# Feed-forward start order, first partial-product copies and bias-table load pacing in the six-stage hybrid kernel

A Trainium2 kernel in raw Bass, reviewed for correctness before it was run.

## The reference

~~~python
import math
import jax, jax.numpy as jnp
from jax import lax
import numpy as np
D_MODEL = 1024
BATCH = 1
SEQ = 512
DEPTH = 2
EPS = 1e-6
D_FF = 2816
GLA_HEADS = 4
GLA_DK = 128
GLA_DV = 256
GLA_GATE_RANK = 16
GLA_GATE_TAU = 16.0
GLA_CHUNK = 64
GLA_QK = GLA_HEADS * GLA_DK
GLA_V = GLA_HEADS * GLA_DV
SSD_HEADS = 16
SSD_HEADDIM = 64
SSD_STATE = 128
SSD_GROUPS = 2
SSD_CONV = 4
SSD_CHUNK = 128
SSD_INNER = SSD_HEADS * SSD_HEADDIM
SSD_BC = SSD_GROUPS * SSD_STATE
SSD_CONV_CH = SSD_INNER + 2 * SSD_BC
HY_IN_SIZES = (GLA_QK, GLA_QK, GLA_V, GLA_V, GLA_GATE_RANK, SSD_INNER, SSD_CONV_CH, SSD_HEADS)
HY_IN_WIDTH = 2 * GLA_QK + 2 * GLA_V + GLA_GATE_RANK + SSD_INNER + SSD_CONV_CH + SSD_HEADS
MIX_WIDTH = GLA_V + SSD_INNER
DSA_HEADS = 16
DSA_Q_RANK = 256
DSA_LATENT = 128
DSA_VDIM = 64
IDX_HEADS = 16
IDX_DIM = 64
TOPK_MAX = 256
Q_BLOCK = 128
REL_BUCKETS = 32
REL_MAX_DIST = 128
kernel_name = 'hybrid_gla_ssd_dsa_macaron'
def rmsnorm(x, g):
    xf = x.astype(jnp.float32)
    y = xf * lax.rsqrt(jnp.mean(xf * xf, axis=-1, keepdims=True) + EPS)
    return (y * g.astype(jnp.float32)).astype(x.dtype)
def layernorm(x, g, b):
    xf = x.astype(jnp.float32)
    mu = jnp.mean(xf, axis=-1, keepdims=True)
    var = jnp.mean(jnp.square(xf - mu), axis=-1, keepdims=True)
    y = (xf - mu) * lax.rsqrt(var + EPS)
    return (y * g.astype(jnp.float32) + b.astype(jnp.float32)).astype(x.dtype)
def swiglu(h, wg, wu, wd):
    return (jax.nn.silu(h @ wg) * (h @ wu)) @ wd
def split_cols(t, sizes):
    idx = np.cumsum(np.array(sizes))[:-1].tolist()
    return jnp.split(t, idx, axis=-1)
def to_chunks(t, c):
    b, s = t.shape[0], t.shape[1]
    return jnp.moveaxis(t.reshape(b, s // c, c, *t.shape[2:]), 1, 0)
def from_chunks(t):
    t = jnp.moveaxis(t, 0, 1)
    return t.reshape(t.shape[0], t.shape[1] * t.shape[2], *t.shape[3:])
def causal_depthwise_conv(x, w, b):
    k, ch = w.shape
    y = lax.conv_general_dilated(x, w.reshape(k, 1, ch).astype(x.dtype), window_strides=(1,),
                                 padding=[(k - 1, 0)], dimension_numbers=('NWC', 'WIO', 'NWC'),
                                 feature_group_count=ch)
    return y + b.astype(x.dtype)
def gla_chunked(q, k, v, log_a):
    bsz, _, h, dk = q.shape
    dv = v.shape[-1]
    c = GLA_CHUNK
    mask = jnp.tril(jnp.ones((c, c), dtype=bool))[None, :, :, None, None]
    def step(state, inp):
        qc, kc, vc, gc = [t.astype(jnp.float32) for t in inp]
        b = jnp.cumsum(gc, axis=1)
        o_inter = jnp.einsum('bihk,bhkv->bihv', qc * jnp.exp(b), state)
        diff = b[:, :, None] - b[:, None]
        decay = jnp.exp(jnp.where(mask, diff, -jnp.inf))
        attn = jnp.einsum('bijhk,bjhk->bijh', qc[:, :, None] * decay, kc)
        o_intra = jnp.einsum('bijh,bjhv->bihv', attn, vc)
        b_last = b[:, -1]
        k_dec = kc * jnp.exp(b_last[:, None] - b)
        state = state * jnp.exp(b_last)[..., None] + jnp.einsum('bjhk,bjhv->bhkv', k_dec, vc)
        return state, o_inter + o_intra
    state0 = jnp.zeros((bsz, h, dk, dv), jnp.float32)
    _, o = lax.scan(step, state0, (to_chunks(q, c), to_chunks(k, c), to_chunks(v, c), to_chunks(log_a, c)))
    return from_chunks(o).astype(v.dtype)
def ssd_chunked(x, dt, a, bm, cm):
    bsz, _, h, p = x.shape
    n = bm.shape[-1]
    rep = h // bm.shape[2]
    c = SSD_CHUNK
    mask = jnp.tril(jnp.ones((c, c), dtype=bool))[None, :, :, None]
    def step(state, inp):
        xc, dtc, bc, cc = [t.astype(jnp.float32) for t in inp]
        bc = jnp.repeat(bc, rep, axis=2)
        cc = jnp.repeat(cc, rep, axis=2)
        acum = jnp.cumsum(dtc * a.astype(jnp.float32), axis=1)
        diff = acum[:, :, None] - acum[:, None]
        seg = jnp.exp(jnp.where(mask, diff, -jnp.inf))
        xdt = xc * dtc[..., None]
        scores = jnp.einsum('bihn,bjhn->bijh', cc, bc) * seg
        y_intra = jnp.einsum('bijh,bjhp->bihp', scores, xdt)
        y_inter = jnp.einsum('bihn,bhpn->bihp', cc * jnp.exp(acum)[..., None], state)
        a_last = acum[:, -1]
        w = jnp.exp(a_last[:, None] - acum)[..., None]
        state = state * jnp.exp(a_last)[..., None, None] + jnp.einsum('bjhn,bjhp->bhpn', bc * w, xdt)
        return state, y_intra + y_inter
    state0 = jnp.zeros((bsz, h, p, n), jnp.float32)
    _, y = lax.scan(step, state0, (to_chunks(x, c), to_chunks(dt, c), to_chunks(bm, c), to_chunks(cm, c)))
    return from_chunks(y).astype(x.dtype)
def gla_ssd_mixer(h, w_in, gla_w_gate2, gla_b_gate, gla_norm_g, ssd_conv_w, ssd_conv_b,
                  ssd_dt_bias, ssd_a_log, ssd_d, ssd_norm_g, w_out):
    bsz, s, _ = h.shape
    q, k, v, r, g_lr, z, xbc, dt = split_cols(h @ w_in, HY_IN_SIZES)
    q = q.reshape(bsz, s, GLA_HEADS, GLA_DK) * (GLA_DK ** -0.5)
    k = k.reshape(bsz, s, GLA_HEADS, GLA_DK)
    v = v.reshape(bsz, s, GLA_HEADS, GLA_DV)
    log_a = jax.nn.log_sigmoid((g_lr @ gla_w_gate2 + gla_b_gate).astype(jnp.float32)) / GLA_GATE_TAU
    o_gla = gla_chunked(q, k, v, log_a.reshape(bsz, s, GLA_HEADS, GLA_DK))
    o_gla = rmsnorm(o_gla, gla_norm_g.reshape(GLA_HEADS, GLA_DV)).reshape(bsz, s, GLA_V)
    o_gla = o_gla * jax.nn.silu(r)
    xbc = jax.nn.silu(causal_depthwise_conv(xbc, ssd_conv_w, ssd_conv_b))
    xs, bm, cm = split_cols(xbc, (SSD_INNER, SSD_BC, SSD_BC))
    xs = xs.reshape(bsz, s, SSD_HEADS, SSD_HEADDIM)
    dt = jax.nn.softplus((dt + ssd_dt_bias).astype(jnp.float32))
    a = -jnp.exp(ssd_a_log.astype(jnp.float32))
    y = ssd_chunked(xs, dt, a, bm.reshape(bsz, s, SSD_GROUPS, SSD_STATE), cm.reshape(bsz, s, SSD_GROUPS, SSD_STATE))
    y = (y + ssd_d[:, None].astype(y.dtype) * xs).reshape(bsz, s, SSD_INNER) * jax.nn.silu(z)
    y = rmsnorm(y.reshape(bsz, s, SSD_GROUPS, SSD_INNER // SSD_GROUPS),
                ssd_norm_g.reshape(SSD_GROUPS, SSD_INNER // SSD_GROUPS)).reshape(bsz, s, SSD_INNER)
    return jnp.concatenate([o_gla, y], axis=-1) @ w_out
def t5_bucket(rel):
    max_exact = REL_BUCKETS // 2
    relf = jnp.maximum(rel, 1).astype(jnp.float32)
    large = max_exact + (jnp.log(relf / max_exact) / math.log(REL_MAX_DIST / max_exact)
                         * (REL_BUCKETS - max_exact)).astype(jnp.int32)
    large = jnp.minimum(large, REL_BUCKETS - 1)
    return jnp.where(rel < max_exact, rel, large)
def dsa_mixer(h, w_dq, q_norm_g, w_uq, w_dkv, kv_norm_g, w_uv, w_o,
              idx_w_q, idx_w_k, idx_ln_g, idx_ln_b, idx_w_w, rel_bias):
    bsz, s, _ = h.shape
    q_lat = rmsnorm(h @ w_dq, q_norm_g)
    q = (q_lat @ w_uq).reshape(bsz, s, DSA_HEADS, DSA_LATENT)
    kv = rmsnorm(h @ w_dkv, kv_norm_g)
    q_idx = (q_lat @ idx_w_q).reshape(bsz, s, IDX_HEADS, IDX_DIM)
    k_idx = layernorm(h @ idx_w_k, idx_ln_g, idx_ln_b)
    w_idx = (h @ idx_w_w) * (IDX_HEADS ** -0.5 * IDX_DIM ** -0.5)
    topk = min(TOPK_MAX, s // 4)
    nb = s // Q_BLOCK
    key_pos = jnp.arange(s)
    def one_block(inp):
        qb, qib, wb, start = inp
        qpos = start + jnp.arange(Q_BLOCK)
        idx_logits = jnp.einsum('bqhd,bsd->bqhs', qib, k_idx).astype(jnp.float32)
        score = jnp.einsum('bqhs,bqh->bqs', jax.nn.relu(idx_logits), wb.astype(jnp.float32))
        score = jnp.where((key_pos[None, :] <= qpos[:, None])[None], score, -jnp.inf)
        _, sel = lax.top_k(score, topk)
        valid = sel <= qpos[None, :, None]
        kv_sel = jax.vmap(lambda kvb, ib: kvb[ib])(kv, sel)
        logits = jnp.einsum('bqhc,bqkc->bqhk', qb, kv_sel).astype(jnp.float32) * (DSA_LATENT ** -0.5)
        bias = rel_bias[t5_bucket(jnp.maximum(qpos[None, :, None] - sel, 0))]
        logits = logits + jnp.moveaxis(bias, 3, 2).astype(jnp.float32)
        logits = jnp.where(valid[:, :, None, :], logits, -jnp.inf)
        p = jax.nn.softmax(logits, axis=-1).astype(kv.dtype)
        return jnp.einsum('bqhk,bqkc->bqhc', p, kv_sel)
    o_lat = lax.map(one_block, (to_chunks(q, Q_BLOCK), to_chunks(q_idx, Q_BLOCK),
                                to_chunks(w_idx, Q_BLOCK), jnp.arange(nb) * Q_BLOCK))
    o_lat = from_chunks(o_lat)
    o = jnp.einsum('bshc,hcd->bshd', o_lat, w_uv).reshape(bsz, s, DSA_HEADS * DSA_VDIM)
    return o @ w_o
def setup_inputs(seed: int = 0) -> dict:
    key = jax.random.key(seed)
    keys = jax.random.split(key, 64)
    counter = [0]
    def nk():
        counter[0] += 1
        return keys[counter[0] - 1]
    def w(shape, fan_in):
        return jax.random.normal(nk(), shape, jnp.float32) * (fan_in ** -0.5)
    def gain(shape):
        return 1.0 + 0.02 * jax.random.normal(nk(), shape, jnp.float32)
    def small(shape, scale=0.02):
        return scale * jax.random.normal(nk(), shape, jnp.float32)
    ne, no = (DEPTH + 1) // 2, DEPTH // 2
    x = jax.random.normal(nk(), (BATCH, SEQ, D_MODEL), jnp.float32)
    dt0 = jnp.exp(jax.random.uniform(nk(), (ne, SSD_HEADS), jnp.float32, math.log(1e-3), math.log(1e-1)))
    ssd_dt_bias = dt0 + jnp.log(-jnp.expm1(-dt0))
    ssd_a_log = jnp.log(jax.random.uniform(nk(), (ne, SSD_HEADS), jnp.float32, 1.0, 16.0))
    return {
        'x': x,
        'ffn_norm_g': gain((DEPTH, 2, D_MODEL)),
        'ffn_w_gate': w((DEPTH, 2, D_MODEL, D_FF), D_MODEL),
        'ffn_w_up': w((DEPTH, 2, D_MODEL, D_FF), D_MODEL),
        'ffn_w_down': w((DEPTH, 2, D_FF, D_MODEL), D_FF),
        'mix_norm_g': gain((DEPTH, D_MODEL)),
        'hy_w_in': w((ne, D_MODEL, HY_IN_WIDTH), D_MODEL),
        'gla_w_gate2': w((ne, GLA_GATE_RANK, GLA_QK), GLA_GATE_RANK),
        'gla_b_gate': small((ne, GLA_QK), 0.1),
        'gla_norm_g': gain((ne, GLA_V)),
        'ssd_conv_w': w((ne, SSD_CONV, SSD_CONV_CH), SSD_CONV),
        'ssd_conv_b': small((ne, SSD_CONV_CH)),
        'ssd_dt_bias': ssd_dt_bias,
        'ssd_a_log': ssd_a_log,
        'ssd_d': gain((ne, SSD_HEADS)),
        'ssd_norm_g': gain((ne, SSD_INNER)),
        'hy_w_out': w((ne, MIX_WIDTH, D_MODEL), MIX_WIDTH),
        'dsa_w_dq': w((no, D_MODEL, DSA_Q_RANK), D_MODEL),
        'dsa_q_norm_g': gain((no, DSA_Q_RANK)),
        'dsa_w_uq': w((no, DSA_Q_RANK, DSA_HEADS * DSA_LATENT), DSA_Q_RANK),
        'dsa_w_dkv': w((no, D_MODEL, DSA_LATENT), D_MODEL),
        'dsa_kv_norm_g': gain((no, DSA_LATENT)),
        'dsa_w_uv': w((no, DSA_HEADS, DSA_LATENT, DSA_VDIM), DSA_LATENT),
        'dsa_w_o': w((no, DSA_HEADS * DSA_VDIM, D_MODEL), DSA_HEADS * DSA_VDIM),
        'idx_w_q': w((no, DSA_Q_RANK, IDX_HEADS * IDX_DIM), DSA_Q_RANK),
        'idx_w_k': w((no, D_MODEL, IDX_DIM), D_MODEL),
        'idx_ln_g': gain((no, IDX_DIM)),
        'idx_ln_b': small((no, IDX_DIM)),
        'idx_w_w': w((no, D_MODEL, IDX_HEADS), D_MODEL),
        'rel_bias': small((REL_BUCKETS, DSA_HEADS), 0.5),
        'final_norm_g': gain((D_MODEL,)),
    }
def reference(x, ffn_norm_g, ffn_w_gate, ffn_w_up, ffn_w_down, mix_norm_g,
              hy_w_in, gla_w_gate2, gla_b_gate, gla_norm_g, ssd_conv_w, ssd_conv_b,
              ssd_dt_bias, ssd_a_log, ssd_d, ssd_norm_g, hy_w_out,
              dsa_w_dq, dsa_q_norm_g, dsa_w_uq, dsa_w_dkv, dsa_kv_norm_g, dsa_w_uv, dsa_w_o,
              idx_w_q, idx_w_k, idx_ln_g, idx_ln_b, idx_w_w, rel_bias, final_norm_g):
    for layer in range(DEPTH):
        h = rmsnorm(x, ffn_norm_g[layer, 0])
        x = x + 0.5 * swiglu(h, ffn_w_gate[layer, 0], ffn_w_up[layer, 0], ffn_w_down[layer, 0])
        h = rmsnorm(x, mix_norm_g[layer])
        i = layer // 2
        if layer % 2 == 0:
            x = x + gla_ssd_mixer(h, hy_w_in[i], gla_w_gate2[i], gla_b_gate[i], gla_norm_g[i],
                                  ssd_conv_w[i], ssd_conv_b[i], ssd_dt_bias[i], ssd_a_log[i],
                                  ssd_d[i], ssd_norm_g[i], hy_w_out[i])
        else:
            x = x + dsa_mixer(h, dsa_w_dq[i], dsa_q_norm_g[i], dsa_w_uq[i], dsa_w_dkv[i],
                              dsa_kv_norm_g[i], dsa_w_uv[i], dsa_w_o[i], idx_w_q[i], idx_w_k[i],
                              idx_ln_g[i], idx_ln_b[i], idx_w_w[i], rel_bias)
        h = rmsnorm(x, ffn_norm_g[layer, 1])
        x = x + 0.5 * swiglu(h, ffn_w_gate[layer, 1], ffn_w_up[layer, 1], ffn_w_down[layer, 1])
    return rmsnorm(x, final_norm_g)
_drawn_inputs = setup_inputs
def setup_inputs(seed=0):
    import zlib
    import numpy as np
    out = dict(_drawn_inputs(seed))
    spreads = {}
    factors = {'ffn_norm_g': 2.902,
     'gla_b_gate': 2.834,
     'gla_norm_g': 5.303,
     'ssd_conv_b': 2.781,
     'ssd_d': 3.588,
     'ssd_norm_g': 3.74,
     'dsa_q_norm_g': 5.105,
     'dsa_kv_norm_g': 8.0,
     'idx_ln_g': 5.681,
     'idx_ln_b': 6.356,
     'final_norm_g': 2.773}
    for name, (base, spread) in spreads.items():
        noise = np.random.default_rng([zlib.crc32(name.encode()), seed]).standard_normal(out[name].shape)
        drawn = base * np.exp(spread * noise) if base else spread * noise
        out[name] = __import__('jax').numpy.asarray(drawn.astype(out[name].dtype))
    for name, factor in factors.items():
        out[name] = (out[name] * factor).astype(out[name].dtype)
    return out
~~~

## The kernel before

This version passed the check below.

Parts that the change does not touch are left out, as marked.

~~~python
from contextlib import ExitStack
import concourse.bass as bass
from concourse import mybir
F32 = mybir.dt.float32
F32R = mybir.dt.float32r
I32 = mybir.dt.int32
I8 = mybir.dt.int8
ALU = mybir.AluOpType
ACT = mybir.ActivationFunctionType
KB = 1024
P = 128
TOK = 512
D = 1024
KT = D // P
TT = TOK // P
HALF = [slice(0, TOK // 2), slice(TOK // 2, TOK)]
D_FF = 2816
FT = D_FF // P
EPS = 1e-6
GH, GDK, GDV, GRANK, GTAU = 4, 128, 256, 16, 16.0
GVT = GH * GDV // P
SH, SHD, SN, SG, TAPS = 16, 64, 128, 2, 4
SI = SH * SHD
XT = (SI + 2 * SG * SN) // P
HY_Q, HY_K, HY_V = 0, GH * GDK, 2 * GH * GDK
HY_R = HY_V + GH * GDV
HY_G = HY_R + GH * GDV
HY_Z = HY_G + GRANK
HY_XBC = HY_Z + SI
HY_DT = HY_XBC + XT * P
DT0 = 64
LEVELS, FAR, NEAR = 7, 2, 32
AH, AL, AV, AQR = 16, 128, 64, 256
IH, IDIM, TOPK = 16, 64, min(256, TOK // 4)
REL_BUCKETS, REL_MAX_DIST = 32, 128
LINE = TOK + P
LAG, RING = 4, 8
SKEW = 16
EARLY = TT * AH - 8
MASKED, TAKEN = -1e30, -3e38
SLOTS = 4
UC = KT * P
HC = UC // 2
PHASES = ((0, 4), (4, 4), (8, 4), (12, 4), (16, 6))
PLAIN = 4
BB, BA, BC = 0, 2, 6
STAGES = ["ffn0", "mix0", "ffn1", "ffn2", "mix1", "ffn3"]
def build_program(nc, a, out):
    ctx = ExitStack()
    with ctx:
        def sb(name, shape, dt=F32):
            return ctx.enter_context(nc.sbuf_tensor(name, shape, dt))
        def sem(name):
            return ctx.enter_context(nc.semaphore(name))
# ... lines 55 to 68 left out
        ps = ctx.enter_context(nc.psum_tensor("ps", [P, 8, 512], F32))
        ARENA = 99 * KB + 768
# ... lines 71 to 107 left out
        NEAR_BANK = {FAR: 0, FAR + 1: 1, FAR + 2: 2, FAR + 3: 3, FAR + 4: 0, LEVELS: 0}
# ... lines 109 to 128 left out
        acum_dram = nc.dram_tensor("acum_scratch", (SH, TOK), F32).ap()
# ... lines 130 to 158 left out
        line_dram = nc.dram_tensor("line_scratch", (AH, SKEW, LINE), F32).ap()
        NU = {"ffn": 2 * FT + (len(PHASES) - 1) * KT // 2 + KT, "mix0": 1 + 8 + 2 * GVT + KT + SI // P + XT + KT, "mix1": 18}
        NX = {"ffn": len(PHASES) * KT, "mix0": 2 * KT, "mix1": KT}
# ... lines 162 to 166 left out
        NUNITS = un
        OPS, NORMS, XNORM = {}, {}, {}
# ... lines 169 to 179 left out
        FFNS = [st for st in STAGES if st.startswith("ffn")]
        LAST, LAST_N = PHASES[-1]
        NDOWN = (len(PHASES) - 1) * KT
        def gate_unit(st, f):
            return UB[st] + 2 * f + max(0, min(f, LAST + 4) - 4)
        def pack_unit(st, f):
            return gate_unit(st, f) + 2
        up_of, width = {}, [UC] * NUNITS
        for q, st in enumerate(FFNS):
            for f in range(PLAIN, FT):
                up_of[gate_unit(st, f) + 1] = (FT - PLAIN) * q + f - PLAIN
# ... lines 191 to 196 left out
        GATED = {"gla": 0, "ssd": KT}
# ... lines 198 to 201 left out
        GROUP_BANKS = (2, 6, 4)
        Z_BANKS = (1, 6, 7)
        def SPREAD_BANK(st):
            return 7 if st.startswith("ffn") else 3
        GAIN = {st: KT * int(st[3]) if st.startswith("ffn") else 32 + KT * int(st[3]) for st in STAGES}
        parts = [1] * NUNITS
        if "mix0" in UB:
            parts[UB["mix0"]] = 4
        if "mix1" in UB:
            parts[UB["mix1"]] = 3
        LAND, acc = [], [0] * SLOTS
        for n in range(NUNITS):
# ... lines 214 to 217 left out
        consts_ready, mask_steps = sem("consts_ready"), sem("mask_steps")
        params_landed, pool_landed = sem("params_landed"), sem("pool_landed")
        LINE_OUT, GATE_IN, SUMS_OUT = 16, 48, 64
        BIAS_IN = SUMS_OUT + 16 * (P // SKEW + 1)
# ... lines 222 to 240 left out
        X_WHOLE = xn - 2
# ... lines 242 to 267 left out
        IN_BIAS = [r for r in range(3 * AH, TT * AH) if r % 2 == 0 or r > EARLY]
        k_top, k_mask, k_causal = sem("k_top"), sem("k_mask"), sem("k_causal")
        R0, X0, V_ORDER = 9, 17, (1, 2, 3, 0)
        CONV = (8, 9, 10, 11) + tuple(range(8))
        T1 = X0 if "mix0" in STAGES else 0
        SCORE_BANKS = (0, 3, 2, 4 + (T1 + 2) % 4, 4 + (T1 + 3) % 4)
        TURN_BANKS = [2 + r % 2 for r in range(TT * AH - 2)] + [0, 1]
        NS, NA = (TT - 1) * IH, (TT - 2) * IH
        wg, wu, wd = a["ffn_w_gate"], a["ffn_w_up"], a["ffn_w_down"]
        w_in, w_out = a["hy_w_in"][0], a["hy_w_out"][0]
        GB_B, GB_N, GB_CB, GB_SN, GB_Q, GB_KV, GB_F, GB_CW = 48, 52, 60, 72, 80, 82, 83, 128
        block = ctx.enter_context(nc.Block())
        @block.sync
        def _(sp):
# ... lines 282 to 318 left out
            def column_params():
# ... lines 320 to 328 left out
                sp.dma_start(bucket_sb[:, :], a["bucket_onehot"]).then_inc(params_landed, 16)
            for st in STAGES:
                n = UB[st]
                if st.startswith("ffn"):
                    q = int(st[3])
                    g_src, u_src, d_src = (kp(w[q // 2, q % 2]) for w in (wg, wu, wd))
                    for f in range(FT):
                        for j in range(2):
                            if n + 2 * f + j > 1:
                                load(gate_unit(st, f) + j, 0, [(slot(gate_unit(st, f) + j), (g_src, u_src)[j][:, :, f * P:(f + 1) * P])])
                        if n == 0 and f == 1:
                            with nc.allow_non_contiguous_dma(reason="a few parameters, one number each"):
                                row_params()
                                column_params()
                        if 4 <= f < LAST + 4:
                            f0, c0 = f // 4 * 4 - 4, 2 * (f % 4) * P
                            load(pack_unit(st, f), 0, [(slot(pack_unit(st, f), 4, 2 * P), d_src[:, f0:f0 + 4, c0:c0 + 2 * P])])
                    n = columns(gate_unit(st, FT - 1) + 2, d_src[:, LAST:FT, :], 0, KT, LAST_N)
                elif st == "mix0":
                    w = kp(w_in)
                    s0 = slot(n)
# ... lines 350 to 376 left out
            for t in range(TT):
                for c in range(2):
                    if t < 2:
                        sp.wait_ge(low_half_out, 2 * t + c + 1)
                    elif c == 0:
                        sp.wait_ge(low_half_out, t + 3)
                    else:
# ... lines 384 to 387 left out
        def _(pool):
# ... lines 389 to 408 left out
            def ffn(st):
                pool.wait_ge(gate_scaled, PLAIN * FFNS.index(st) + 2)
                for f in range(PLAIN, FT):
                    weight_sums(st, f)
            ffn("ffn0")
            pool.wait_ge(l_ev, 2)
            pool.dma_start(line_dram, line[:, :].rearrange("h (o c) -> h o c", o=1).to_broadcast([AH, SKEW, LINE])).then_inc(pool_landed, 16)
            if "mix0" in STAGES:
                pool.wait_ge(x_upd, XB["mix0"])
                pool.wait_ge(pool_landed, LINE_OUT)
                for r0 in (0, 32):
                    pool.dma_start(small[r0:r0 + GRANK, :], a["gla_w_gate2"][0]).then_inc(pool_landed, 16)
                pool.memset(gla_attn[:, :, :, :], 0.0).then_inc(g_zero, 1)
                pool.memset(gla_diag[:, :, :, :], 0.0).then_inc(g_zero, 1)
                pool.wait_ge(g_zero, 2)
                pool.wait_ge(g_mask, LEVELS - FAR + 1)
                for b in range(P // NEAR):
                    r = slice(b * NEAR, (b + 1) * NEAR)
                    pool.tensor_copy(gla_attn[r, :, :, r], gla_diag[r, :, :, :]).then_inc(pool_made, 1)
                pool.wait_ge(s_acum, TT)
                pool.dma_start(acum_dram, dt_tmp[DT0:DT0 + SH, 2, :]).then_inc(pool_landed, 16)
                pool.wait_ge(pool_landed, SUMS_OUT)
                pool.wait_ge(x_upd, XB["mix0"] + KT)
                for c in range(TT):
                    if c >= 2:
                        pool.wait_ge(s_y, SG * (c - 1))
                    pool.dma_start(acum_rows[:, c % 2, :, :],
                                   acum_dram[:, c * P:(c + 1) * P].rearrange("(o h) t -> o h t", o=1).to_broadcast([P, SH, P])
                                   ).then_inc(s_acb[c % 2], 16)
            ffn("ffn1")
            ffn("ffn2")
            if "mix1" in STAGES:
                pool.wait_ge(prod_done, 5 * (FFNS.index("ffn2") + 1) * (FT - PLAIN))
                for j, p0 in enumerate(range(0, P, SKEW)):
                    lines = bass.AP(tensor=line_dram.tensor, offset=P - 1 - p0, ap=[[LINE - 1, SKEW], [SKEW * LINE, AH], [1, TOK]])
                    pool.dma_start(bias_rows[p0:p0 + SKEW, :, :], lines).then_inc(pool_landed, 16)
                pool.dma_start(w_uv_sb[:, :, :], a["dsa_w_uv"][0].rearrange("h c d -> c h d")).then_inc(pool_landed, 16)
                pool.memset(causal_neg[:, :], 0.0).then_inc(a_cneg, 1)
                pool.wait_ge(a_cneg, 1)
                pool.affine_select(out=causal_neg[:, :], in_=causal_neg[:, :], compare_op=ALU.is_ge, fill=MASKED,
                                   base=0, pattern=[[-1, P]], channel_multiplier=1).then_inc(a_cneg, 1)
                pool.wait_ge(a_cneg, 2)
                pool.wait_ge(pool_landed, BIAS_IN)
                for h in range(AH):
                    pool.tensor_tensor(bias_rows[:, h, TOK - P:TOK], bias_rows[:, h, TOK - P:TOK], causal_neg[:, :], ALU.add).then_inc(pool_made, 1)
                pool.wait_ge(d_trev, 1)
                for h in range(IH):
                    g = NA + h
                    pool.wait_ge(d_relu, g + 1)
                    wcol = index_w_tok[:, TT - 1, h:h + 1]
                    if h == 0:
                        pool.tensor_scalar(index_scores[:, TT - 2, :], sq[:, g % 3, :], wcol, 1.0, ALU.mult, ALU.mult).then_inc(d_last, 1)
                    else:
                        pool.tensor_scalar(sq[:, g % 3, :], sq[:, g % 3, :], wcol, 1.0, ALU.mult, ALU.mult).then_inc(d_wtd, 1)
                        pool.wait_ge(d_wtd, h)
                        pool.wait_ge(d_last, h)
                        pool.tensor_tensor(index_scores[:, TT - 2, :], index_scores[:, TT - 2, :], sq[:, g % 3, :], ALU.add).then_inc(d_last, 1)
                for r in range(TT * AH - 2):
                    w = P * (r // AH + 1)
                    pool.wait_ge(a_rec, r + 1)
                    q = r % RING
                    pool.tensor_scalar(probs[:, q, 0:w], probs[:, q, 0:w], stat[:, 2, q:q + 1], 1.0,
                                       ALU.mult, ALU.mult).then_inc(a_nrm, 1)
            ffn("ffn3")
        @block.scalar
        def _(act):
            def produce_hi(n, i=0):
                if n >= NUNITS:
                    return
                s = n % SLOTS
                act.wait_ge(raw_landed[s], LAND[n] + 16 * i)
                if n >= SLOTS:
                    act.wait_ge(unit_used, n - SLOTS + 1 + 4 * i)
                if n in up_of:
                    act.wait_ge(t_made, 4 * up_of[n] + 2)
# ... lines 484 to 498 left out
            def line_out():
                act.wait_ge(params_turned, 2)
                act.activation(line[:, 0:TOK], ps[REL_BUCKETS:REL_BUCKETS + AH, 6, :], ACT.Copy).then_inc(l_ev, 1)
                act.wait_ge(params_turned, 4)
                act.activation(line[:, TOK:LINE], ps[REL_BUCKETS:REL_BUCKETS + AH, 7, 0:P], ACT.Copy).then_inc(l_ev, 1)
                act.activation(gains[:, 32:91], ps[:, 7, P + 32:P + 91], ACT.Copy).then_inc(gains_ready, 1)
                act.activation(gains[:, GB_CW:GB_CW + 48], ps[:, 7, 2 * P:2 * P + 48], ACT.Copy).then_inc(gains_ready, 1)
            def rms_out(st):
                act.wait_ge(bc_done, NORMS[st] + 1)
                act.activation(rms_rows[:, :], ps[:, SPREAD_BANK(st), :], ACT.Copy).then_inc(rb_ready, 1)
# ... lines 509 to 513 left out
            def ffn(st, nxt):
                n, q = UB[st], FFNS.index(st)
                fb, gb, kb = FT * q, PLAIN * q, (FT - PLAIN) * q
                def silu(f):
                    act.wait_ge(gate_scaled, gb + f + 2)
                    act.activation(silu_gate[:, f % 2, :], silu_gate[:, f % 2, :], ACT.Silu).then_inc(silu_done, 1)
                def silu_half(f, half):
                    k, dst = kb + f - PLAIN, silu_gate[:, f % 2, HALF[half]]
                    if half == 0:
                        act.wait_ge(gate_low_steps, 2 * k + 2)
                    else:
                        act.wait_ge(gate_high_steps, 2 * k + 1)
                    act.activation(dst, dst, ACT.Silu).then_inc(silu_half_done, 1)
                def keep(f, i):
                    k, j = kb + f - PLAIN, f % 2
                    act.wait_ge(prod_done, 5 * k + i + 1)
                    dst, bank, half = ((silu_gate, BB, 0), (prod, BB, 0), (silu_gate, BC, 1), (prod, BB, 1))[i]
                    if i == 0:
                        act.wait_ge(mul_done, fb + f)
                    if i == 1:
                        act.wait_ge(alo_done, fb + f)
                    act.activation(dst[:, j, HALF[half]], ps[:, bank + j, HALF[0]], ACT.Copy).then_inc(kept, 1)
                def act_high(f):
                    act.wait_ge(mul_done, fb + f + 2)
                    act.activation(act_hi[:, f % 8, :], prod[:, f % 2, :], ACT.Copy).then_inc(ahi_done, 1)
                def s_high(i):
                    k0, half = ((0, 0), (4, 1), (0, 1), (4, 0))[i]
                    dst = s_hi[:, i, :, :] if i < 3 else h_hi[:, 0:4, HALF[1]]
                    act.wait_ge(s_made, 4 * (q + 1))
                    if i == 3:
                        act.wait_ge(unit_used, n + 2 * PLAIN)
                    act.activation(dst, s_raw[:, k0:k0 + 4, HALF[half]], ACT.Copy).then_inc(s_hi_ready, 1)
                def t_high(f):
                    k = kb + f - PLAIN
                    act.wait_ge(t_made, 4 * (k + 1))
                    if k >= 2:
                        act.wait_ge(prod_done, 5 * (k - 1))
                    act.activation(mix_hi[:, f % 2, :], mix_raw, ACT.Copy).then_inc(t_hi_ready, 1)
                act.wait_ge(x_upd, XB[st])
                for k in range(KT):
                    act.activation(s_raw[:, k, :], x[:, k, :], ACT.Copy, scale=gains[:, GAIN[st] + k:GAIN[st] + k + 1]).then_inc(s_hi_ready, 1)
                produce_hi(n + 4)
                rms_out(st)
                s_high(0)
                s_high(1)
                silu(0)
                produce_hi(n + 5)
                s_high(2)
                act_high(0)
                produce_hi(n + 6)
                silu(1)
                produce_hi(n + 7)
                act_high(1)
                t_high(PLAIN)
                produce_hi(n + 8)
                silu(2)
                produce_hi(n + 9)
                act_high(2)
                if st == STAGES[0]:
                    line_out()
                for f in range(PLAIN, FT):
                    nxt_unit = gate_unit(st, f) + 2
                    if f == PLAIN:
                        silu(f - 1)
                    else:
                        silu_half(f - 1, 1)
                    if f == PLAIN:
                        s_high(3)
                    produce_hi(nxt_unit)
                    act_high(f - 1)
                    if f < FT - 1:
                        t_high(f + 1)
                    keep(f, 0)
                    produce_hi(nxt_unit + 1)
                    if f >= LAST + 4:
                        keep(f, 1)
                        silu_half(f, 0)
                    else:
                        produce_hi(nxt_unit + 2)
                        keep(f, 1)
                        silu_half(f, 0)
                    keep(f, 2)
                    keep(f, 3)
                n = gate_unit(st, FT - 1) + 2
                produce_hi(n + 2)
                silu_half(FT - 1, 1)
                produce_hi(n + 3)
                act_high(FT - 1)
                for m in range(KT if nxt != "final" else KT - 2):
                    produce_hi(n + m + SLOTS)
                    next_x(nxt, XB[st] + NDOWN, m)
            def mix0(nxt):
                n = UB["mix0"]
                act.wait_ge(params_landed, 16 * 19)
                produce_hi(n + SLOTS)
                rms_out("mix0")
                for t in range(1, 4):
                    produce_hi(n + t + SLOTS)
                R = slice(DT0, DT0 + SH)
                act.wait_ge(s_dta, 1)
                act.activation(dt_tmp[R, 0, :], small[R, :], ACT.Abs).then_inc(s_dt, 1)
                act.wait_ge(s_dt, 1)
                act.activation(dt_tmp[R, 0, :], dt_tmp[R, 0, :], ACT.Exp, scale=-1.0).then_inc(s_dt, 1)
                act.wait_ge(g_gate_b, GH + 1)
                g0, g1 = gla_level[:, 0, :, :], gla_level[:, 1, :, :]
                act.activation(g0, g1, ACT.Abs).then_inc(g_abs, 1)
# ... lines 620 to 646 left out
                for s in range(8):
                    if s % 4 == 3:
                        for i, c in enumerate(V_ORDER):
                            if i < TT - 1:
                                act.wait_ge(v_half_mm, (TT - 1) * (s // 4) + i + 1)
# ... lines 652 to 658 left out
                    if 0 < s <= FAR:
                        blocks_out(s - 1)
                    if s + 2 < LEVELS and s != 2:
                        level_exp(s + 2)
                    if s == LEVELS - 1:
# ... lines 664 to 683 left out
                operand_hi("gla", o_hi, lambda d: r_gate(7) if d == 3 else None)
                n0 = UB["mix0"] + 25
                for m in range(KT):
                    act.wait_ge(h_normed, m + 1)
# ... lines 688 to 735 left out
                for m in range(KT):
                    act.wait_ge(s_gate, m + 1)
                    act.activation(y_hi[:, m, :], xbc[:, m, :], ACT.Copy, scale=gains[:, GB_SN + m:GB_SN + m + 1]).then_inc(ohi_done, 1)
                    act.activation(ysq[:, m, :], xbc[:, m, :], ACT.Square).then_inc(sq_ready, 1)
                n0 = UB["mix0"] + NU["mix0"] - KT
                for m in range(KT):
                    produce_hi(n0 + m + SLOTS)
# ... lines 743 to 749 left out
            def mix1(nxt):
                n = UB["mix1"]
                produce_hi(n + SLOTS)
                rms_out("mix1")
                produce_hi(n + 1 + SLOTS)
                act.wait_ge(tile_out, T1 + 4 + 2)
# ... lines 756 to 780 left out
                def score_out(q):
                    w = P * (q % 4 // 2 + 2) if q < NA else TOK
                    act.wait_ge(d_ix, q + 1)
                    if q >= NA + 3:
                        act.wait_ge(d_last, q - NA - 2)
                    elif q >= 3:
                        act.wait_ge(d_acc, q - 2)
                    act.activation(sq[:, q % 3, 0:w], ps[:, SCORE_BANKS[q % 5], 0:w], ACT.Relu).then_inc(d_relu, 1)
# ... lines 789 to 798 left out
                NR = TT * AH
# ... lines 800 to 823 left out
                for r0 in range(0, NR + LAG + 4, 2):
# ... lines 825 to 830 left out
                    if LAG <= r0 < NR + LAG:
                        for r in pair:
                            p_out(r - LAG)
                    if r0 >= LAG + 2 and (r0 - LAG - 2) % 8 == 6:
                        values_out((r0 - LAG - 2) // 8)
                    if EARLY <= r0 < EARLY + KT:
# ... lines 837 to 840 left out
                    if r0 in (NR - 2, NR + LAG + 2):
                        half = r0 // NR
                        act.wait_ge(a_o, 2 * TT - 1 + half)
                        for d in range(4 * half, 4 * half + 4):
                            act.activation(o_hi[:, d, TOK - P:TOK], att_out[:, d, TOK - P:TOK], ACT.Copy).then_inc(ohi_done, 1)
                n0 = n + NU["mix1"] - KT
                for m in range(KT):
                    produce_hi(n0 + m + SLOTS)
                    next_x(nxt, XB["mix1"], m)
            act.wait_ge(consts_ready, 1)
            act.activation(rs[:, 3, 8:9], ones[:, 0:1], ACT.Copy)
# ... lines 852 to 864 left out
            produce_hi(3)
            for k, st in enumerate(STAGES):
                nxt = (STAGES + ["final"])[k + 1]
                if st.startswith("ffn"):
                    ffn(st, nxt)
                elif st == "mix0":
                    mix0(nxt)
                else:
                    mix1(nxt)
            def half_square(m, g):
                act.wait_ge(x_upd, X_WHOLE + 2 * g + m - KT + 3)
# ... lines 876 to 878 left out
            def half_gained(m, g):
                act.activation(x_gained[:, m, HALF[g]], x[:, m, HALF[g]], ACT.Copy, scale=gains[:, GB_F + m:GB_F + m + 1]).then_inc(x_gained_ready, 1)
            def scaled(t, c, turned, g):
                act.wait_ge(rstd_ready, NORMS["final"] + 1 + g)
                act.wait_ge(x_turned, KT + turned)
# ... lines 884 to 889 left out
            half_square(KT - 1, 1)
            scaled(0, 0, 1, 0)
            scaled(0, 1, 2, 0)
            half_gained(KT - 1, 1)
            scaled(1, 0, 3, 0)
            scaled(1, 1, 4, 0)
            scaled(2, 0, 5, 1)
            scaled(3, 0, 8, 1)
        @block.vector
        def _(dve):
# ... lines 900 to 911 left out
            def newton(val, y, t, amid=None):
                step(dve.tensor_scalar(t.bitcast(I32), val.bitcast(I32), 1, None, ALU.logical_shift_right))
                step(dve.tensor_scalar(y.bitcast(I32), t.bitcast(I32), -1.0, float(0x5f3759df), ALU.mult, ALU.add))
                for r in range(3):
# ... lines 916 to 918 left out
                    if r < 2:
                        step(last)
                    if r == 0 and amid:
                        amid()
                return last
# ... lines 924 to 954 left out
            def last_updates(xc, n, scale, nxt, groups=None):
                for m in range(KT if nxt != "final" else KT - 2):
# ... lines 957 to 960 left out
                    if m:
                        next_low(nxt, m - 1)
                        add_square(nxt, m - 1)
                    if m < KT - 1 and not (groups and m == KT - 2):
                        produce_lo(n + m + SLOTS)
                if nxt == "final":
# ... lines 967 to 999 left out
            def ffn(st, nxt):
                n, q = UB[st], FFNS.index(st)
                fb, gb, kb = FT * q, PLAIN * q, (FT - PLAIN) * q
                def h_sums():
# ... lines 1004 to 1017 left out
                def t_low(f):
                    dve.wait_ge(t_hi_ready, kb + f - PLAIN + 1)
                    dve.tensor_tensor(mix_lo[:, f % 2, :], mix_raw, mix_hi[:, f % 2, :].bitcast(F32), ALU.subtract).then_inc(t_lo_ready, 1)
                def scaled(f):
                    j, F = f % 2, fb + f
                    if f == 0:
# ... lines 1024 to 1039 left out
                    dve.tensor_tensor(prod[:, f % 2, :], gate, prod[:, f % 2, :], ALU.mult).then_inc(mul_done, 1)
                def act_low(f):
                    dve.wait_ge(ahi_done, fb + f + 1)
                    dve.tensor_tensor(act_lo[:, f % 8, :], prod[:, f % 2, :], act_hi[:, f % 8, :].bitcast(F32), ALU.subtract).then_inc(alo_done, 1)
                def gate_low(f):
                    k, j = kb + f - PLAIN, f % 2
                    dst = silu_gate[:, j, HALF[0]]
                    dve.wait_ge(unit_used, gate_unit(st, f) + 1)
                    dve.wait_ge(kept, 4 * k + 1)
                    dve.tensor_tensor(dst, ps[:, BA + j, HALF[0]], dst, ALU.add).then_inc(gate_low_steps, 1)
                    dve.wait_ge(gate_low_steps, 2 * k + 1)
                    dve.tensor_tensor(dst, dst, rms_rows[:, HALF[0]], ALU.mult).then_inc(gate_low_steps, 1)
                def up_sums(f):
                    k, j = kb + f - PLAIN, f % 2
                    dve.wait_ge(kept, 4 * k + 4)
                    dve.tensor_tensor(prod[:, j, HALF[1]], prod[:, j, HALF[1]], silu_gate[:, j, HALF[1]], ALU.add).then_inc(up_high_summed, 1)
                    dve.wait_ge(unit_used, gate_unit(st, f) + 2)
                    dve.tensor_tensor(prod[:, j, HALF[0]], ps[:, BC + j, HALF[0]], prod[:, j, HALF[0]], ALU.add).then_inc(up_scaled, 1)
                def gate_high(f):
                    k, j = kb + f - PLAIN, f % 2
                    dve.wait_ge(prod_done, 5 * (k + 1))
                    dve.wait_ge(up_high_summed, k + 1)
                    dve.tensor_tensor(silu_gate[:, j, HALF[1]], ps[:, BB + j, HALF[0]], rms_rows[:, HALF[1]], ALU.mult).then_inc(gate_high_steps, 1)
                def add_down(f, j):
                    d = 2 * (f - 4) + j
                    if j == 0:
                        dve.wait_ge(down_done, NDOWN // 2 * q + d // 2 + 1)
                    else:
                        dve.wait_ge(unit_used, pack_unit(st, f) + 1)
                    dve.wait_ge(x_upd, XB[st] + d)
                    xt = x[:, d % KT:d % KT + 1, :]
                    dve.scalar_tensor_tensor(out=xt, in0=ps[:, 4 + j:5 + j, :], scalar=0.5, in1=xt,
                                             op0=ALU.mult, op1=ALU.add).then_inc(x_upd, 1)
                h_sums()
                produce_lo(n + 4)
                s_low(0)
                scaled(0)
                s_low(1)
                product(0)
                produce_lo(n + 5)
                s_low(2)
                act_low(0)
                produce_lo(n + 6)
                scaled(1)
                product(1)
                produce_lo(n + 7)
                act_low(1)
                t_low(PLAIN)
                produce_lo(n + 8)
                scaled(2)
                product(2)
                produce_lo(n + 9)
                act_low(2)
                for f in range(PLAIN, FT):
                    nxt_unit = gate_unit(st, f) + 2
                    added = 4 <= f - 1 < LAST + 4
                    if f == PLAIN:
                        scaled(f - 1)
                    else:
                        gate_high(f - 1)
                    product(f - 1)
                    if f == PLAIN:
                        s_low(3)
                    act_low(f - 1)
                    if added:
                        add_down(f - 1, 0)
                    produce_lo(nxt_unit)
                    if added:
                        add_down(f - 1, 1)
                    gate_low(f)
                    produce_lo(nxt_unit + 1)
                    if f < FT - 1:
                        t_low(f + 1)
                    if f < LAST + 4:
                        produce_lo(nxt_unit + 2)
                    up_sums(f)
                n = gate_unit(st, FT - 1) + 2
# ... lines 1117 to 1122 left out
            def mix0(nxt):
                n = UB["mix0"]
                dve.wait_ge(params_landed, 16 * 19)
                dve.wait_ge(gains_ready, 3)
# ... lines 1127 to 1135 left out
                R = slice(DT0, DT0 + SH)
# ... lines 1137 to 1268 left out
                def last_gate(d):
                    if d == 3:
                        tile(R0 + 7, gla_gate[:, 7, :])
                    if d == KT - 2:
                        gated(KT - 1)
                dve.wait_ge(pool_landed, SUMS_OUT)
                operand(z, OPS["gla"], gla_vT, lambda d: d // 2, o_hi, o_lo, last_gate)
                produce_lo(n + 24 + SLOTS)
# ... lines 1277 to 1420 left out
            def mix1(nxt):
# ... lines 1422 to 1427 left out
                def latent_rms(i, bank, cols):
# ... lines 1429 to 1432 left out
                    newton(rs[:, 0, lo:hi], rs[:, 1, lo:hi], rs[:, 2, lo:hi]).then_inc(d_rs, 1)
                def scaled(t, dst):
                    dve.wait_ge(unit_used, n + t + 1)
                    return dve.tensor_tensor(dst, ps[0:dst.shape[0], 4 + (T1 + t) % 4, :], rms_rows[0:dst.shape[0], :], ALU.mult)
                produce_lo(n + SLOTS)
                dve.wait_ge(rb_ready, XNORM["mix1"] + 1)
                scaled(0, index_k_raw[0:IDIM, :]).then_inc(d_kx, 1)
                W = slice(IDIM, IDIM + IH)
                dve.scalar_tensor_tensor(out=index_k_raw[W, :], in0=ps[W, 4 + T1 % 4, :], scalar=float(IH) ** -0.5 * float(IDIM) ** -0.5,
                                         in1=rms_rows[W, :], op0=ALU.mult, op1=ALU.mult).then_inc(tile_out, 1)
                scaled(1, q_latent_raw[:, 0, :]).then_inc(tile_out, 1)
                produce_lo(n + 1 + SLOTS)
                scaled(2, q_latent_raw[:, 1, :]).then_inc(tile_out, 1)
                latent_rms(1, 2, ((0, IDIM), (4, AQR)))
                produce_lo(n + 2 + SLOTS)
# ... lines 1448 to 1451 left out
                for d in range(2):
                    dve.wait_ge(d_hi, d + 1)
                    dve.tensor_tensor(q_latent_lo[:, d, :], sq[:, d, :], q_latent_hi[:, d, :].bitcast(F32), ALU.subtract).then_inc(d_ql, 1)
                scaled(3, kv_raw[:, :]).then_inc(d_kvr, 1)
                dve.wait_ge(d_bc, 2)
                dve.wait_ge(d_kc, 1)
# ... lines 1458 to 1465 left out
                ROUNDS, FIRST_ROUNDS = TOPK // 8, 24
# ... lines 1467 to 1514 left out
                NR = TT * AH
                def fold_mask(r):
                    h = r % AH
                    dve.wait_ge(k_mask, TT - 1)
                    dve.tensor_tensor(bias_rows[:, h, :], bias_rows[:, h, :], att_mask[:, TT - 1, :].bitcast(F32), ALU.add).then_inc(b_mask, 1)
                def row_max(r):
                    b, h = r // AH, r % AH
# ... lines 1522 to 1652 left out
        def _(pe):
# ... lines 1654 to 1724 left out
            def bias_line_and_params():
                pe.wait_ge(params_landed, 16 * 19)
                pe.wait_ge(x_upd, KT)
                pe.matmul(ps[REL_BUCKETS:REL_BUCKETS + AH, 6, :], rel_bias_sb[:, :], bucket_sb[:, 0:TOK], start=True, stop=True)
                pe.matmul(ps[REL_BUCKETS:REL_BUCKETS + AH, 7, 0:P], rel_bias_sb[:, :], bucket_sb[:, TOK:LINE], start=True, stop=True, skip_group_check=True).then_inc(params_turned, 1)
                pe.transpose(ps[:, 7, P:P + 91], prow[0:91, 0, :], ident[0:91, 0:91]).then_inc(params_turned, 1)
                pe.transpose(ps[:, 7, 2 * P:2 * P + 48], prow[0:48, 1, :], ident[0:48, 0:48]).then_inc(params_turned, 1)
# ... lines 1732 to 1757 left out
            def ffn(st, nxt):
# ... lines 1759 to 1828 left out
                def down(m, ks):
# ... lines 1830 to 1838 left out
                    for k in ks:
                        if m == 0:
                            pe.wait_ge(alo_done, fb + LAST + k + 2)
                        r = (LAST + k) % 8
                        wh, wl = w_hi[:, s, k * P:(k + 1) * P], w_lo[:, s, k * P:(k + 1) * P]
# ... lines 1844 to 1910 left out
            def mix0(nxt):
                n = UB["mix0"]
                first_units(n, (4, 5), "mix0")
                for t in (2, 3):
                    unit(n + t, 4 + t, h_hi, h_lo, KT)
                    pe.wait_ge(pool_landed, GATE_IN)
                    pe.wait_ge(g_gate_b, 1)
                    for h in (2 * t - 4, 2 * t - 3):
                        R = slice(32 * (h % 2), 32 * (h % 2) + GRANK)
# ... lines 1920 to 2015 left out
                R = slice(DT0, DT0 + SH)
# ... lines 2017 to 2152 left out
            def mix1(nxt):
# ... lines 2154 to 2164 left out
                def blocks(t, ks):
                    u = n + t
                    if ks[0] == 0:
                        pe.wait_ge(x_upd, XB["mix1"] - 3 + (T1 + t) % 4)
                        pe.wait_ge(tile_out, T1 + t + 1)
                        pe.wait_ge(lo_ready, u + 1)
# ... lines 2171 to 2178 left out
                for t in range(2):
                    pe.wait_ge(x_upd, XB["mix1"] - 3 + (T1 + t) % 4)
                    pe.wait_ge(tile_out, T1 + t + 1)
                first_units(n, [4 + (T1 + u) % 4 for u in range(2)], "mix1")
# ... lines 2183 to 2189 left out
                R = slice(IDIM, IDIM + IH)
# ... lines 2191 to 2200 left out
                latent_spread(0, 4).then_inc(d_bc, 1)
                pe.wait_ge(rb_ready, XNORM["mix1"] + 1)
                latent_spread(3, 0).then_inc(d_bc, 1)
                blocks(3, range(5, KT))
# ... lines 2205 to 2218 left out
                def score(q):
                    t, b = (q // 4, q % 4 // 2 + 1) if q < NA else ((q - NA) // 2, TT - 1)
                    w = P * (b + 1)
                    R = slice((q % 2) * IDIM, (q % 2 + 1) * IDIM)
# ... lines 2223 to 2248 left out
                pe.wait_ge(d_relu, NS - 2)
                pe.wait_ge(pool_landed, BIAS_IN)
                NR = TT * AH
                def p_turn(r):
# ... lines 2253 to 2263 left out
                def head_values_mm(j):
# ... lines 2265 to 2268 left out
                    pe.matmul(ps[:, 4 + j % 2, :], kvT[:, (j // 2) * P:(j // 2 + 1) * P],
                              w_uv_sb[:, 8 * (j % 2):8 * (j % 2) + 8, :].rearrange("p h d -> p (h d)"), start=True, stop=True).then_inc(v_mm, 1)
                def weighted_pair(r):
                    b, h = r // AH, r % AH
# ... lines 2273 to 2333 left out
                for m in range(2, KT):
                    if m >= 4:
                        pe.wait_ge(x_upd, XB["mix1"] + m - 3)
                    unit(n0 + m, 4 + m % 4, o_hi, o_lo, KT, 0)
            pe.wait_ge(consts_ready, 5)
# ... lines 2339 to 2352 left out
            LOW, HIGH = range(4), range(4, KT)
# ... lines 2354 to 2368 left out
_INS = ["x", "ffn_norm_g", "ffn_w_gate", "ffn_w_up", "ffn_w_down", "mix_norm_g", "final_norm_g",
# ... lines 2370 to 2382 left out
def kernel(**inputs):
# ... lines 2384 to 2388 left out
    for name in _INS:
        arrays[f"in_{name}"] = np.ascontiguousarray(inputs[name])
        aps[name] = nc.dram_tensor(f"in_{name}", arrays[f"in_{name}"].shape, F32, kind="ExternalInput").ap()
    for name, value in _CONSTS().items():
        arrays[f"in_{name}"] = value
        aps[name] = nc.dram_tensor(f"in_{name}", value.shape, F32, kind="ExternalInput").ap()
    out = nc.dram_tensor("out", (1, TOK, D), F32, kind="ExternalOutput").ap()
# ... lines 2396 to 2399 left out
~~~

## The change

The change reorders work between engines without altering the arithmetic. In the first feed-forward stage the RMS row copy, the first gate scaling and the first SiLU move ahead of the operand sums. The first partial product is copied out of PSUM earlier in the two trips that follow no packed down-projection unit. Before the sparse-attention mixer, the Pool engine builds its causal mask first, then issues the eight bias-row loads one at a time as weight units are consumed, so that they do not crowd the weight stream.

~~~diff
--- before.py
+++ after.py
@@ -438,16 +438,17 @@
             ffn("ffn1")
             ffn("ffn2")
             if "mix1" in STAGES:
                 pool.wait_ge(prod_done, 5 * (FFNS.index("ffn2") + 1) * (FT - PLAIN))
-                for j, p0 in enumerate(range(0, P, SKEW)):
-                    lines = bass.AP(tensor=line_dram.tensor, offset=P - 1 - p0, ap=[[LINE - 1, SKEW], [SKEW * LINE, AH], [1, TOK]])
-                    pool.dma_start(bias_rows[p0:p0 + SKEW, :, :], lines).then_inc(pool_landed, 16)
-                pool.dma_start(w_uv_sb[:, :, :], a["dsa_w_uv"][0].rearrange("h c d -> c h d")).then_inc(pool_landed, 16)
                 pool.memset(causal_neg[:, :], 0.0).then_inc(a_cneg, 1)
                 pool.wait_ge(a_cneg, 1)
                 pool.affine_select(out=causal_neg[:, :], in_=causal_neg[:, :], compare_op=ALU.is_ge, fill=MASKED,
                                    base=0, pattern=[[-1, P]], channel_multiplier=1).then_inc(a_cneg, 1)
+                for j, p0 in enumerate(range(0, P, SKEW)):
+                    pool.wait_ge(unit_used, UB["mix1"] - 2 + j)
+                    lines = bass.AP(tensor=line_dram.tensor, offset=P - 1 - p0, ap=[[LINE - 1, SKEW], [SKEW * LINE, AH], [1, TOK]])
+                    pool.dma_start(bias_rows[p0:p0 + SKEW, :, :], lines).then_inc(pool_landed, 16)
+                pool.dma_start(w_uv_sb[:, :, :], a["dsa_w_uv"][0].rearrange("h c d -> c h d")).then_inc(pool_landed, 16)
                 pool.wait_ge(a_cneg, 2)
                 pool.wait_ge(pool_landed, BIAS_IN)
                 for h in range(AH):
                     pool.tensor_tensor(bias_rows[:, h, TOK - P:TOK], bias_rows[:, h, TOK - P:TOK], causal_neg[:, :], ALU.add).then_inc(pool_made, 1)
@@ -549,15 +550,21 @@
                     if k >= 2:
                         act.wait_ge(prod_done, 5 * (k - 1))
                     act.activation(mix_hi[:, f % 2, :], mix_raw, ACT.Copy).then_inc(t_hi_ready, 1)
                 act.wait_ge(x_upd, XB[st])
+                if st == STAGES[0]:
+                    rms_out(st)
                 for k in range(KT):
                     act.activation(s_raw[:, k, :], x[:, k, :], ACT.Copy, scale=gains[:, GAIN[st] + k:GAIN[st] + k + 1]).then_inc(s_hi_ready, 1)
                 produce_hi(n + 4)
-                rms_out(st)
+                if st == STAGES[0]:
+                    silu(0)
+                else:
+                    rms_out(st)
                 s_high(0)
                 s_high(1)
-                silu(0)
+                if st != STAGES[0]:
+                    silu(0)
                 produce_hi(n + 5)
                 s_high(2)
                 act_high(0)
                 produce_hi(n + 6)
@@ -576,15 +583,19 @@
                     if f == PLAIN:
                         silu(f - 1)
                     else:
                         silu_half(f - 1, 1)
+                    produce_hi(nxt_unit)
                     if f == PLAIN:
+                        keep(f, 0)
                         s_high(3)
-                    produce_hi(nxt_unit)
+                    elif f - 1 == LAST + 4:
+                        keep(f, 0)
                     act_high(f - 1)
                     if f < FT - 1:
                         t_high(f + 1)
-                    keep(f, 0)
+                    if f != PLAIN and f - 1 != LAST + 4:
+                        keep(f, 0)
                     produce_hi(nxt_unit + 1)
                     if f >= LAST + 4:
                         keep(f, 1)
                         silu_half(f, 0)
@@ -1069,12 +1080,15 @@
                     dve.wait_ge(x_upd, XB[st] + d)
                     xt = x[:, d % KT:d % KT + 1, :]
                     dve.scalar_tensor_tensor(out=xt, in0=ps[:, 4 + j:5 + j, :], scalar=0.5, in1=xt,
                                              op0=ALU.mult, op1=ALU.add).then_inc(x_upd, 1)
+                if st == STAGES[0]:
+                    scaled(0)
                 h_sums()
                 produce_lo(n + 4)
                 s_low(0)
-                scaled(0)
+                if st != STAGES[0]:
+                    scaled(0)
                 s_low(1)
                 product(0)
                 produce_lo(n + 5)
                 s_low(2)
~~~

## The check

The check is the build for the chip, then a run in the instruction-level simulator with its race detector on. The run must end, and the outputs must be finite and agree with the reference within bounds. The ways it can end:

A. it passes
B. a data race: two accesses to the same memory (SBUF, PSUM or DRAM) that nothing orders, a PSUM bank conflict among them
C. a semaphore race: a wait that different increments can meet, or an increment or clear that is not ordered with a wait and can change what the wait sees
D. deadlock or hang: instructions wait on each other for ever, whether the build finds the cycle, the simulator stops, or the run times out
E. NaN or inf turns up in an output or on the way
F. wrong values: finite, but they differ from the reference by more than the check allows
G. a read of memory that was never written or still holds another tile's data, or an access out of bounds
H. the build refuses the kernel: no space, an operand or instruction that the hardware rules do not allow, or a check of the builder such as low-precision accumulation
I. the chip stops the program with an error

## The review, before the run

**Early `keep(f, 0)` at f = 4 (least trust).** ACT now waits on `prod_done >= 5*k + 1` before it runs `s_high(3)`. This would hang if the first product needed the fourth sum.
- The visible consumers fix the scheme as a seven-product block multiply. `gate_low` adds bank BA to the first kept value. `up_sums` adds kept 3 to kept 2, and bank BC to kept 1.
- Product 1 is therefore a plain quadrant of h times the gate weights. `s_high(3)` overwrites `h_hi[:, 0:4, HALF[1]]`, the quadrant the scheme no longer reads, and its sum belongs to the up product that closes with `unit_used` gate + 2.
- Product 1 needs unit n+8. `produce_hi(n + 8)` and `produce_lo(n + 8)` both sit in the prologue.
- Any wait on f = 3 evacuation is met by `scaled(3)` and `product(3)`, which precede `s_low(3)` on DVE. `silu(3)` precedes the keep on ACT.
- The PE body is not shown. A PE wait on all four sums before product 1 would deadlock, but it would also stall PE in the old order.

**Early `keep(f, 0)` at f = 21.** `f - 1 == LAST + 4` with LAST = 16 gives f = 21, the last trip.
- Its weights are units UB+58 and UB+59, produced in trip 20. No pack unit lies between trips 20 and 21.
- The keep no longer follows `act_high(20)`, so its own wait `mul_done >= fb + f` now carries the ordering. `act_high(f)` waits for `fb + f + 2`, so `product(f)` corresponds to that count. `fb + 21` is therefore `product(19)`, the previous reader of `silu_gate[:, 1]`. The same count at f = 4 gives `product(2)`.
- The keep reads bank 1 while `gate_high(20)` reads bank 0. The Trainium skill's PSUM page makes same-bank access by two engines an error; these are different banks.
- `kept` and `s_hi_ready` keep their increment counts and internal order.

**First-stage start.**
- ACT order: `rms_out`, eight `s_raw` copies, `produce_hi(4)`, `silu(0)`, `s_high(0)`.
- DVE order: `scaled(0)`, `h_sums`, `produce_lo(4)`, `s_low(0)`.
- `scaled(0)` needs the RMS rows and units 0 and 1. `rms_out` needs `bc_done`, and after the `x_upd` wait it now precedes everything else in ACT's stage. `h_sums` needs the `s_raw` copies, which precede `silu(0)`. No cycle appears, provided the rstd Newton step is before `ffn`; the hidden gap around `h_sums` and `s_low` has little room for it.
- `silu(0)` waits for `gate_scaled >= 2`. Since `silu(3)` waits for 5, one extra increment must occur early, at startup or in `scaled(0)`. A later source is unlikely.

**Pool released earlier in ffn0.** `pool.wait_ge(gate_scaled, ... + 2)` can now pass before `h_sums`. The sums for f = 4 combine units 8 and 9. Their slots reload only after units 4 and 5 have been split, and `produce_lo(4)` still follows `h_sums`. The data path therefore keeps the order. `mix_raw` already coexists with live `s_raw`, because `t_high(PLAIN)` precedes `s_high(3)`.

**Bias loads.** Waits run from UB−2 to UB+5, so the last needs mix1 units 0 to 4 used.
- mix1 has 18 units and the last eight are the output projection, which leaves ten before it. PE reaches `pool_landed >= BIAS_IN` only after `d_relu >= NS - 2`. That needs index queries, hence unit 4 or a later one. Nothing visible before unit 4 waits on these loads.
- BIAS_IN = 64 + 16·9 = 208. Eight bias loads plus `w_uv` still give 144, at the 16 per DMA the Trainium skill's DMA page describes.
- `bias_rows` is written later than before and its readers still wait. `causal_neg` keeps its `prod_done` guard and both `a_cneg` waits.

**Safe in a line each.** Shapes, dtypes, access patterns and arithmetic are unchanged. No new tensor is read. `unit_used` serves the new waits as a running count of consumed units.

A 87%, B 3%, C 1%, D 7%, E 0.5%, F 0.5%, G 0.5%, H 0.3%, I 0.2%.
Forecast: A.

## The result

The version passed the check. It also gave the right result on a Trainium2 chip.

## An earlier try

An earlier version of this change deadlocked:

~~~text
DeadlockException: Deadlock detected!
simulate(): machine quiescent with 12 timeline(s) still parked — deadlock:
  core 0 I-1563: parked on SemWait { wait: SyncWait { sync_type: semaphore, id: 106, ant_name: Some("unit_used"), wait_mode: sem_ge_imm, wait_value: Some(268), wait_reg: None }, receive_overhead_ns: 8 }
  core 0 I-21008: parked on SemWait { wait: SyncWait { sync_type: semaphore, id: 217, ant_name: Some("a_const"), wait_mode: sem_ge_imm, wait_value: Some(2), wait_reg: None }, receive_overhead_ns: 12 }
  core 0 I-4370: parked on SemWait { wait: SyncWait { sync_type: semaphore, id: 159, ant_name: Some("tile_out"), wait_mode: sem_ge_imm, wait_value: Some(23), wait_reg: None }, receive_overhead_ns: 8 }
  core 0 I-4372: parked on DeviceAcquire { device: Engine { engine: Activation, component: WAIT_STAGE }, role: OTHER, parts: DeviceParts { mask: 65535, mode: 0 } }
  core 0 I-4373: parked on DeviceAcquire { device: Engine { engine: Activation, component: WAIT_STAGE }, role: OTHER, parts: DeviceParts { mask: 65535, mode: 0 } }
[cut]
~~~

From that version to this one:

~~~diff
--- before.py
+++ after.py
@@ -433,27 +433,27 @@
                     if c >= 2:
                         pool.wait_ge(s_y, SG * (c - 1))
                     pool.dma_start(acum_rows[:, c % 2, :, :],
                                    acum_dram[:, c * P:(c + 1) * P].rearrange("(o h) t -> o h t", o=1).to_broadcast([P, SH, P])
                                    ).then_inc(s_acb[c % 2], 16)
             ffn("ffn1")
             ffn("ffn2")
             if "mix1" in STAGES:
                 pool.wait_ge(prod_done, 5 * (FFNS.index("ffn2") + 1) * (FT - PLAIN))
+                pool.memset(causal_neg[:, :], 0.0).then_inc(a_cneg, 1)
+                pool.wait_ge(a_cneg, 1)
+                pool.affine_select(out=causal_neg[:, :], in_=causal_neg[:, :], compare_op=ALU.is_ge, fill=MASKED,
+                                   base=0, pattern=[[-1, P]], channel_multiplier=1).then_inc(a_cneg, 1)
                 for j, p0 in enumerate(range(0, P, SKEW)):
                     pool.wait_ge(unit_used, UB["mix1"] - 2 + j)
                     lines = bass.AP(tensor=line_dram.tensor, offset=P - 1 - p0, ap=[[LINE - 1, SKEW], [SKEW * LINE, AH], [1, TOK]])
                     pool.dma_start(bias_rows[p0:p0 + SKEW, :, :], lines).then_inc(pool_landed, 16)
                 pool.dma_start(w_uv_sb[:, :, :], a["dsa_w_uv"][0].rearrange("h c d -> c h d")).then_inc(pool_landed, 16)
-                pool.memset(causal_neg[:, :], 0.0).then_inc(a_cneg, 1)
-                pool.wait_ge(a_cneg, 1)
-                pool.affine_select(out=causal_neg[:, :], in_=causal_neg[:, :], compare_op=ALU.is_ge, fill=MASKED,
-                                   base=0, pattern=[[-1, P]], channel_multiplier=1).then_inc(a_cneg, 1)
                 pool.wait_ge(a_cneg, 2)
                 pool.wait_ge(pool_landed, BIAS_IN)
                 for h in range(AH):
                     pool.tensor_tensor(bias_rows[:, h, TOK - P:TOK], bias_rows[:, h, TOK - P:TOK], causal_neg[:, :], ALU.add).then_inc(pool_made, 1)
                 pool.wait_ge(d_trev, 1)
                 for h in range(IH):
                     g = NA + h
                     pool.wait_ge(d_relu, g + 1)
                     wcol = index_w_tok[:, TT - 1, h:h + 1]
~~~

## Which parts matter

Each of these was run through the same check:

- the change without its part at lines 442 to 445 (from `for j, p0 in enumerate(range(0, P, SKEW)):`) of the kernel before: failed with a data race ("RaceCondition: Single-core race (core 0) / WRITE(bias_rows_97) without proper synchronization with prior op WRITE(bias_rows_97) that updates pool_landed to 80, but this WRITE only waited on pool_landed >= 64. Both are SDMA packets (numbered per (queue, engine) ring, over the whole run, in the order their producers registered them): prior is packets on SWDGE queue 0 (qPoolDynamic) engines 0,1,2,3,4,5,6,7,8,9,10,11,12,13,14,15 (#8 on engine 0); current is packets on SWDGE queue 0 (qPoolDynamic) engines 0,1,2,3,4,5,6,7,8,9,10,11,12,13,14,15 (#17 on engine 0")
- the change without its part at lines 450 to 450 (from `pool.wait_ge(a_cneg, 2)`) of the kernel before: deadlocked ("DeadlockException: Deadlock detected! / simulate(): machine quiescent with 54 timeline(s) still parked — deadlock: /   core 0 I-1559: parked on SemWait { wait: SyncWait { sync_type: semaphore, id: 110, ant_name: Some("pool_landed"), wait_mode: sem_ge_imm, wait_value: Some(208), wait_reg: None }, receive_overhead_ns: 35 }")
- the change without its part at lines 553 to 559 (from `for k in range(KT):`) of the kernel before: passed the check

## Why

**The Pool block before mix1 carries the change, and the runs speak most clearly about it.** By the `NU` table the stages before mix1 hold 68 + 61 + 68 + 68 = 265 units, so `UB["mix1"]` is 265. `pool.wait_ge(unit_used, UB["mix1"] - 2 + j)` therefore runs from 263 to 270. The last value asks for mix1 units 0 to 4. The output projection starts at `n0 = n + NU["mix1"] - KT`, ten units in, so no paced wait reaches a unit that needs the attention result.

**Mask before loads.** The earlier try deadlocked with the same pacing.
- In Pool's code there, the paced loop came first. The `memset` and `affine_select` that raise `a_cneg` came after it.
- One parked wait is `unit_used` at 268. That equals 263 + 5, trip j = 5, and means mix1 unit 2 not yet used. `scaled(2, ...)` on the Vector engine waits for the same value. The low instruction number fits Pool's earlier place in the code, but this is inferred.
- Another parked wait is `a_const` at 2. The repair moved only the two instructions that raise `a_cneg` and the wait between them, so the `a_const` wait very probably depends on `a_cneg`.
- The likely cycle: the `a_const` waiter stands before the use of mix1 unit 2, Pool waits for that use, and Pool's increments lie behind its own wait.
- ACT's parked wait on `tile_out` at 23 is `act.wait_ge(tile_out, T1 + 4 + 2)`, and it fits as a follower.

Now the mask is built before the first paced wait, and the run ends.

**Counts of `pool_landed`.** `SUMS_OUT` is 64. Eight loads and `w_uv_sb` add 9 × 16, which gives `BIAS_IN` = 208.
- Without the inserted loop and load, the run parked on `pool_landed` at 208.
- With the old loop kept beside the new one, the detector reported two writes of `bias_rows`: the first raises the count to 80, and the second had waited only for 64. Pacing by `unit_used` does not order one Pool DMA after another. The version avoids this race because each slice `p0:p0 + SKEW` is loaded once.

**First-stage start.** With ACT's start left in its old order and the early `scaled(0)` kept on the Vector engine, the check passed. ACT's reordering is thus not needed to pass the check. In the full version `rms_out` stands ahead of the `s_raw` copies, and `h_sums` comes after `scaled(0)`. The passing run shows that these waits close.

**Early `keep(f, 0)`.** At f = 4 and f = 21 it no longer follows `act_high(f - 1)`. It still waits for `prod_done` at 5k + 1 and `mul_done` at `fb + f`. Since `act_high(f)` waits for `fb + f + 2`, that count stands for `product(f - 2)`, the previous reader of the same `silu_gate` half. ACT's own earlier `act_high(f - 2)` (in the prologue for f = 4, in trip 20 for f = 21) already waits for the same count, so by the code the overwrite stays behind that reader even without the wait in `keep` (not run).

**A slip that would break it.** Pacing by `UB["mix1"] + 4 + j` would make the last wait 276, which needs an output-projection unit. That unit needs attention, and the matrix engine waits for `BIAS_IN` first, so a deadlock would be expected (not run).

**Not settled.** No run isolates the early `keep`, or the ACT reordering without the Vector one. Which engine held the `a_const` wait is not printed.

## On a chip

The simulator pass, race detector included, is one run in modelled timing, and the change moves when ACT reads PSUM and when the bias DMAs run. The Trainium skill's PSUM page says a same-bank collision is not stalled but reported, and can return wrong data. The stated result on a Trainium2 chip was right, which supports the ordering but does not cover every timing.

## The review in hindsight

The forecast was right. The step that decided it was the count for the paced loads: waits from `UB−2` to `UB+5`, with ten mix1 units standing before the output projection, and "Eight bias loads plus `w_uv` still give 144". The run without the inserted loads parked on a wait for exactly 208, which confirms the waiter's number; the pass shows that the loads reach it.

There is one real gap. The review put least trust in the early `keep(f, 0)` at f = 4, while the earlier try deadlocked in the Pool block. On the mask it said only "`causal_neg` keeps its `prod_done` guard and both `a_cneg` waits." That checks that the waits are present, not that the increments stand before the new blocking waits.

"Nothing visible before unit 4 waits on these loads" asked the right question, but only of the loads. Pool runs in order, so the same question was due for every increment placed after the loop. The diff shows the move: the mask instructions go ahead of the paced loop. The probable other waiter is not in the printed code, so naming it was not possible, but the dependence on order could have been stated.

## What to carry to other kernels

When a blocking wait is added to an engine's stream, list every increment that comes after it on that engine, and ask whether the awaited progress needs any of them. In the earlier try the paced loads were the same; only the mask's place behind them differed from the version that passed. When DMAs are moved, check both that each still runs once and that the total still meets the waiter's number: a missing set deadlocked at 208, and a doubled set raced on its destination.
